# RMS-normed causal ALiBi attention with SiLU gate, residual and final norm

A Trainium2 kernel in Tile, and a series of changes to it. Each change is traced through the code, then its result is given.

The sequence is one 256-token block, so the mixer reduces to causal softmax attention with ALiBi slopes. It runs over eight head pairs, between an input projection with RMS norm and an output projection with residual and final norm. Projection and score operands are split into high and low F32R parts and multiplied in three products; eight PSUM banks hold the results. Every tile comes from a pool with `bufs=1`, and `raw`, `wh`, `wl`, `qkh`, `nl`, `pT` and `gt` rotate by index. `Plan` collects tasks with engine, cost, due value and named resources, and `order()` simulates the engines and returns an emission order that respects those resources. The waits between engines come from the reads and writes of each tile.

## The reference

~~~python
import jax, jax.numpy as jnp
from jax import lax
import numpy as np
D_MODEL = 1024
BATCH = 1
SEQ = 256
DEPTH = 1
N_HEADS = 16
HEAD_DIM = D_MODEL // N_HEADS
N_MIXERS = 2
MOBA_BLOCK = 256
MOBA_TOPK = 3
MOBA_Q_CHUNK = 64
SB_Q_BLOCK = 128
NORM_EPS = 1e-6
kernel_name = "moba_stickbreaking_interleaved_hybrid"
def rms_norm(x, g):
    xf = x.astype(jnp.float32)
    y = xf * lax.rsqrt(jnp.mean(xf * xf, axis=-1, keepdims=True) + NORM_EPS)
    return (y * g.astype(jnp.float32)).astype(x.dtype)
def alibi_slopes(n_heads):
    return jnp.asarray(2.0 ** (-8.0 * np.arange(1, n_heads + 1) / n_heads), dtype=jnp.float32)
def moba_attention(q, k, v):
    b, h, s, dh = q.shape
    n_blk = -(-s // MOBA_BLOCK)
    s_pad = n_blk * MOBA_BLOCK
    pad = ((0, 0), (0, 0), (0, s_pad - s), (0, 0))
    qp, kp, vp = jnp.pad(q, pad), jnp.pad(k, pad), jnp.pad(v, pad)
    k_blk = kp.reshape(b, h, n_blk, MOBA_BLOCK, dh)
    v_blk = vp.reshape(b, h, n_blk, MOBA_BLOCK, dh)
    k_mean = jnp.mean(k_blk.astype(jnp.float32), axis=3)
    n_sel = min(MOBA_TOPK, n_blk - 1)
    n_chunks = s_pad // MOBA_Q_CHUNK
    slopes = alibi_slopes(h)
    scale = dh ** -0.5
    blk_ar = jnp.arange(MOBA_BLOCK)
    def one_chunk(idx):
        bi = idx // n_chunks
        q0 = (idx % n_chunks) * MOBA_Q_CHUNK
        qf = lax.dynamic_slice_in_dim(qp[bi], q0, MOBA_Q_CHUNK, axis=1).astype(jnp.float32)
        cur = q0 // MOBA_BLOCK
        t_pos = q0 + jnp.arange(MOBA_Q_CHUNK)
        kb, vb = k_blk[bi], v_blk[bi]
        own_k = lax.dynamic_index_in_dim(kb, cur, axis=1, keepdims=False).astype(jnp.float32)
        own_v = lax.dynamic_index_in_dim(vb, cur, axis=1, keepdims=False).astype(jnp.float32)
        s_own = cur * MOBA_BLOCK + blk_ar
        dist_own = (t_pos[:, None] - s_own[None, :]).astype(jnp.float32)
        logit_own = jnp.einsum('hqd,hkd->hqk', qf, own_k) * scale - slopes[:, None, None] * dist_own[None]
        logit_own = jnp.where((s_own[None, :] <= t_pos[:, None])[None], logit_own, -jnp.inf)
        if n_sel == 0:
            probs = jax.nn.softmax(logit_own, axis=-1)
            return jnp.einsum('hqk,hkd->hqd', probs, own_v)
        gate = jnp.einsum('hqd,hnd->hqn', qf, k_mean[bi])
        gate = jnp.where((jnp.arange(n_blk) < cur)[None, None, :], gate, -jnp.inf)
        _, sel = lax.top_k(gate, n_sel)
        sel_valid = sel < cur
        k_sel = jax.vmap(lambda kh, ih: kh[ih])(kb, sel).astype(jnp.float32)
        v_sel = jax.vmap(lambda vh, ih: vh[ih])(vb, sel).astype(jnp.float32)
        s_sel = sel[..., None] * MOBA_BLOCK + blk_ar
        dist_sel = (t_pos[None, :, None, None] - s_sel).astype(jnp.float32)
        logit_sel = jnp.einsum('hqd,hqnkd->hqnk', qf, k_sel) * scale - slopes[:, None, None, None] * dist_sel
        logit_sel = jnp.where(sel_valid[..., None], logit_sel, -jnp.inf)
        n_past = n_sel * MOBA_BLOCK
        logits = jnp.concatenate([logit_sel.reshape(h, MOBA_Q_CHUNK, n_past), logit_own], axis=-1)
        probs = jax.nn.softmax(logits, axis=-1)
        p_sel = probs[..., :n_past].reshape(h, MOBA_Q_CHUNK, n_sel, MOBA_BLOCK)
        p_own = probs[..., n_past:]
        return (jnp.einsum('hqnk,hqnkd->hqd', p_sel, v_sel)
                + jnp.einsum('hqk,hkd->hqd', p_own, own_v))
    outs = lax.map(one_chunk, jnp.arange(b * n_chunks))
    outs = outs.reshape(b, n_chunks, h, MOBA_Q_CHUNK, dh).transpose(0, 2, 1, 3, 4)
    return outs.reshape(b, h, s_pad, dh)[:, :, :s].astype(q.dtype)
def stick_breaking_attention(q, k, v):
    b, h, s, dh = q.shape
    n_qb = s // SB_Q_BLOCK
    scale = dh ** -0.5
    s_pos = jnp.arange(s)
    def one_block(idx):
        bi = idx // n_qb
        q0 = (idx % n_qb) * SB_Q_BLOCK
        qf = lax.dynamic_slice_in_dim(q[bi], q0, SB_Q_BLOCK, axis=1).astype(jnp.float32)
        z = jnp.einsum('hqd,hkd->hqk', qf, k[bi].astype(jnp.float32)) * scale
        t_pos = q0 + jnp.arange(SB_Q_BLOCK)
        strict = (s_pos[None, :] < t_pos[:, None])[None]
        log_1m_beta = jnp.where(strict, jax.nn.log_sigmoid(-z), 0.0)
        suffix = lax.cumsum(log_1m_beta, axis=2, reverse=True) - log_1m_beta
        w = jnp.where(strict, jnp.exp(jax.nn.log_sigmoid(z) + suffix), 0.0)
        return jnp.einsum('hqk,hkd->hqd', w, v[bi].astype(jnp.float32))
    outs = lax.map(one_block, jnp.arange(b * n_qb))
    outs = outs.reshape(b, n_qb, h, SB_Q_BLOCK, dh).transpose(0, 2, 1, 3, 4)
    return outs.reshape(b, h, s, dh).astype(q.dtype)
def mixer_branch(hn, w_in, w_out, mixer_id):
    b, s, d = hn.shape
    proj = jnp.einsum('bsd,de->bse', hn, w_in)
    q, k, v, z = jnp.split(proj, 4, axis=-1)
    to_heads = lambda t: t.reshape(b, s, N_HEADS, HEAD_DIM).transpose(0, 2, 1, 3)
    if mixer_id == 0:
        o = moba_attention(to_heads(q), to_heads(k), to_heads(v))
    else:
        o = stick_breaking_attention(to_heads(q), to_heads(k), to_heads(v))
    o = o.transpose(0, 2, 1, 3).reshape(b, s, d)
    return jnp.einsum('bse,ed->bsd', o * jax.nn.silu(z), w_out)
def setup_inputs(seed: int = 0) -> dict:
    key = jax.random.key(seed)
    k_x, k_g, k_in, k_out, k_f = jax.random.split(key, 5)
    x = jax.random.normal(k_x, (BATCH, SEQ, D_MODEL), jnp.float32)
    norm_g = 1.0 + 0.02 * jax.random.normal(k_g, (DEPTH, D_MODEL), jnp.float32)
    w_in = jax.random.normal(k_in, (DEPTH, D_MODEL, 4 * D_MODEL), jnp.float32) * D_MODEL ** -0.5
    w_out = jax.random.normal(k_out, (DEPTH, D_MODEL, D_MODEL), jnp.float32) * D_MODEL ** -0.5
    final_g = 1.0 + 0.02 * jax.random.normal(k_f, (D_MODEL,), jnp.float32)
    return {"x": x, "norm_g": norm_g, "w_in": w_in, "w_out": w_out, "final_g": final_g}
def reference(x, norm_g, w_in, w_out, final_g):
    h = x
    for i in range(DEPTH):
        h = h + mixer_branch(rms_norm(h, norm_g[i]), w_in[i], w_out[i], i % N_MIXERS)
    return rms_norm(h, final_g)
_drawn_inputs = setup_inputs
def setup_inputs(seed=0):
    import zlib
    import numpy as np
    out = dict(_drawn_inputs(seed))
    spreads = {}
    factors = {'norm_g': 6.975, 'final_g': 2.877}
    for name, (base, spread) in spreads.items():
        noise = np.random.default_rng([zlib.crc32(name.encode()), seed]).standard_normal(out[name].shape)
        drawn = base * np.exp(spread * noise) if base else spread * noise
        out[name] = __import__('jax').numpy.asarray(drawn.astype(out[name].dtype))
    for name, factor in factors.items():
        out[name] = (out[name] * factor).astype(out[name].dtype)
    return out
~~~

## The kernel

This version passes the check below.

~~~python
from contextlib import ExitStack
import concourse.bass as bass
import concourse.tile as tile
from concourse import mybir
from concourse._compat import with_exitstack
from concourse.masks import make_identity
F32 = mybir.dt.float32
F32R = mybir.dt.float32r
BF16 = mybir.dt.bfloat16
AF = mybir.ActivationFunctionType
OP = mybir.AluOpType
S = 256
D = 1024
H = 16
DH = 64
P = 128
ND = D // P
NS = S // P
NP = H // 2
EPS = 1e-6
MASKED = 1.0e30
HALF = (slice(0, DH), slice(DH, P))
BLK = ((slice(0, 128), slice(128, 256)), (slice(128, 384), slice(0, 256)))
class Plan:
    def __init__(self):
        self.tasks = []
        self.last = {}
    def add(self, engine, cost, due, fn, reads=(), writes=(), lat=0.12, slack=0.0):
        n = len(self.tasks)
        deps = set()
        for r in reads:
            w, rs = self.last.setdefault(r, (None, []))
            if w is not None:
                deps.add(w)
            rs.append(n)
        for r in writes:
            w, rs = self.last.get(r, (None, []))
            deps.update(rs)
            if w is not None:
                deps.add(w)
            self.last[r] = (n, [])
        deps.discard(n)
        self.tasks.append((engine, cost, due, fn, deps, lat, slack))
        return n
    def order(self):
        n = len(self.tasks)
        left = [len(t[4]) for t in self.tasks]
        users = [[] for _ in range(n)]
        for i, t in enumerate(self.tasks):
            for d in t[4]:
                users[d].append(i)
        ready = [0.0] * n
        open_ = {}
        for i, t in enumerate(self.tasks):
            open_.setdefault(t[0], [])
            if not left[i]:
                open_[t[0]].append(i)
        free = dict.fromkeys(open_, 0.0)
        wire = 5.4
        out = []
        for _ in range(n):
            best = None
            for e, c in open_.items():
                if not c:
                    continue
                t0 = max(free[e], min(ready[i] for i in c))
                i = min((i for i in c if ready[i] <= t0), key=lambda i: (self.tasks[i][2], i))
                if best is None or (t0, i) < best:
                    best = (t0, i)
            t0, i = best
            e, cost, due, fn, deps, lat, slack = self.tasks[i]
            open_[e].remove(i)
            if e == "SP":
                free[e] = t0 + 0.43
                wire = end = max(wire, t0 + 1.9) + cost
            else:
                free[e] = end = t0 + cost
            out.append((t0, i))
            for u in users[i]:
                ready[u] = max(ready[u], end + lat + self.tasks[u][6])
                left[u] -= 1
                if not left[u]:
                    open_[self.tasks[u][0]].append(u)
        self.starts = sorted(out)
        return [self.tasks[i][3] for _, i in self.starts]
@with_exitstack
def hybrid_trunk(ctx: ExitStack, tc: tile.TileContext, x, norm_g, w_in, w_out, final_g, out):
    nc = tc.nc
    x2 = x.rearrange("b s d -> (b s) d")
    out2 = out.rearrange("b s d -> (b s) d")
    wi = w_in[0].rearrange("(t p) e -> p t e", p=P)
    wo = w_out[0].rearrange("(t p) e -> p t e", p=P)
    one = ctx.enter_context(tc.tile_pool(name="one", bufs=1))
    ps = ctx.enter_context(tc.tile_pool(name="ps", bufs=1, space=bass.MemoryType.PSUM))
    ctx.enter_context(tc.manual_schedule())
    def sb(name, shape, dtype=F32):
        return one.tile(shape, dtype, name=name)
    xs = [sb(f"xs{j}", [P, D]) for j in range(NS)]
    gr, gT = sb("gr", [ND, P]), sb("gT", [P, ND])
    warm, tabl = sb("warm", [P, 256], BF16), sb("tabl", [P, 1])
    ident, mhalf = sb("ident", [P, P]), sb("mhalf", [P, 2])
    dist, bias = sb("dist", [P, S]), sb("bias", [P, H, S])
    zs = sb("zs", [P, ND, S])
    sb("pad0", [P, 24])
    gh, gl = sb("gh", [P, ND, S], F32R), sb("gl", [P, ND, S], F32R)
    sb("pad1", [P, 16])
    nh, nlo = sb("nh", [P, ND, S], F32R), sb("nlo", [P, ND, S], F32R)
    rbc, v, fg = sb("rbc", [P, S]), sb("v", [P, NS, D]), sb("fg", [P, D])
    ss, ms, rstd = sb("ss", [P, NS]), sb("ms", [P, NS]), sb("rstd", [P, NS])
    NRAW, NSPL = 5, 5
    raw = [sb(f"raw{i}", [P, 2 * D]) for i in range(NRAW)]
    sb("pad2", [P, 24])
    wh = [sb(f"wh{i}", [P, D], F32R) for i in range(NSPL)]
    wl = [sb(f"wl{i}", [P, D], F32R) for i in range(NSPL)]
    NQ = 3
    qkh = [sb(f"qkh{i}", [P, 2, S], F32R) for i in range(NQ)]
    qkl = [sb(f"qkl{i}", [P, 2, S], F32R) for i in range(NQ)]
    NN = 3
    nl = [sb(f"nl{i}", [P, 2, 384]) for i in range(NN)]
    st = [sb(f"st{i}", [P, 3, 2, 2]) for i in range(NN)]
    pT = [sb(f"pT{i}", [P, 2, 384]) for i in range(2)]
    gt = [sb(f"gt{i}", [P, S]) for i in range(2)]
    sq, rf = sb("sq", [P, NS, 3]), sb("rf", [P, NS])
    bank = [ps.tile([P, 512], F32, name=f"bank{i}") for i in range(8)]
    nc.sync.dma_start(xs[0][:, :256], x2[0:P, :256])
    nc.scalar.dma_start(xs[1][:, :256], x2[P:, :256])
    nc.scalar.dma_start(gr, norm_g[0].rearrange("(t p) -> t p", p=P))
    for i in range(2):
        a = slice(i * 512, i * 512 + 512)
        nc.sync.dma_start(raw[0][:, a], wi[:, 0, 2 * D + i * 512:2 * D + i * 512 + 512])
    nc.vector.memset(warm, 0.0)
    nc.scalar.activation(tabl, warm[:, :1], AF.Silu)
    make_identity(nc, ident)
    nc.vector.memset(mhalf, -0.5)
    plan = Plan()
    add = plan.add
    V, A, G, T, Q = "DVE", "ACT", "POOL", "PE", "SP"
    def make_dist():
        nc.gpsimd.iota(dist, pattern=[[-1, S]], base=P, channel_multiplier=1,
                       allow_small_or_imprecise_dtypes=True)
        nc.gpsimd.affine_select(dist, dist, pattern=[[-1, S]], compare_op=OP.is_ge, fill=MASKED,
                                base=P, channel_multiplier=1)
    def make_bias(h):
        nc.scalar.activation(bias[:, h, :], dist, AF.Copy, scale=-(DH ** 0.5) * 2.0 ** (-8.0 * (h + 1) / H))
    ROW, UNIT = 2.74, 2.73
    PAIR = 2 * UNIT + 2.5
    V0 = 5.6
    Z0 = V0 + ND * ROW
    A0 = Z0 + ND * UNIT
    O0 = A0 + NP * PAIR
    FIRST = -1000.0
    slot = {}
    loads = 0
    def next_raw():
        nonlocal loads
        loads += 1
        return (loads - 1) % NRAW
    def dma(kb, due, dst, src, writes, reads=()):
        add(Q, kb / 345.0, due, lambda: nc.sync.dma_start(dst, src), reads, writes, lat=0.15)
    def load_x(c, j):
        a = slice(c * 256, c * 256 + 256)
        dma(128, 0.2 + c, xs[j][:, a], x2[j * P:(j + 1) * P, a], [("x", c, j)])
    def load_row(key, w, t, c0, due, parts=1):
        if t % 2 == 0 and (key, t) not in slot:
            slot[key, t] = next_raw()
        s = slot[key, t] = slot[key, t - t % 2]
        n = D // parts
        for i in range(parts):
            o = (t % 2) * D + i * n
            dma(512 / parts, due, raw[s][:, o:o + n], w[:, t, c0 + i * n:c0 + i * n + n],
                [("raw", s, t % 2, k) for k in range(2)[i if parts == 2 else 0:i + 1 if parts == 2 else 2]])
    def load_cols(key, u, c0, due):
        s = next_raw()
        slot[key, u] = slot[key, u + 1] = s
        dma(1024, due, raw[s].rearrange("p (t e) -> p t e", t=ND), wi[:, :, c0:c0 + 256],
            [("raw", s, i, k) for i in range(2) for k in range(2)])
    def cols_of(key, u):
        return raw[slot[key, u]].rearrange("p (t e) -> p t e", t=ND)[:, :, (u % 2) * P:(u % 2 + 1) * P]
    def row_of(key, t):
        return raw[slot[key, t]][:, (t % 2) * D:(t % 2 + 1) * D]
    spl = {}
    nspl = 0
    def split(key, u, src, start, parts=1, grid=None):
        nonlocal nspl
        s = spl[key, u] = nspl % NSPL
        nspl += 1
        n = D // parts
        h_, l_, src = wh[s], wl[s], src
        if grid:
            h_, l_ = (t.rearrange("p (t e) -> p t e", t=grid) for t in (h_, l_))
        for i in range(parts):
            a = slice(i * n, i * n + n) if not grid else slice(0, grid)
            ks = [i] if parts == 2 else [0, 1]
            rw = [("raw", slot[key, u], h, k) for h in [u % 2] for k in ks]
            if grid:
                rw = [("raw", slot[key, u], h, k) for h in range(2) for k in range(2)]
            hi, lo, sr = h_[:, a], l_[:, a], src[:, a]
            add(A, 0.1 + 0.93 / parts, start - 3.0, lambda hi=hi, sr=sr: nc.scalar.copy(hi, sr),
                rw, [("wh", s, k) for k in ks])
            add(V, 0.15 + 1.07 / parts, start - 1.8,
                lambda lo=lo, hi=hi, sr=sr: nc.vector.tensor_sub(lo, sr, hi.bitcast(F32)),
                rw + [("wh", s, k) for k in ks], [("wl", s, k) for k in ks])
    def split_of(s, ks=(0, 1)):
        return [(w, s, k) for w in ("wh", "wl") for k in ks]
    def mm3(acc, ah, al, bh, bl, start, stop):
        nc.tensor.matmul(acc, ah, bh, start=start, stop=False)
        nc.tensor.matmul(acc, al, bh, start=False, stop=False)
        nc.tensor.matmul(acc, ah, bl, start=False, stop=stop)
    def mm3_cols(acc, ah, al, bh, bl, start, stop):
        nc.tensor.matmul(acc, ah, bh, start=start, stop=False)
        nc.tensor.matmul(acc, ah, bl, start=False, stop=False)
        nc.tensor.matmul(acc, al, bh, start=False, stop=stop)
    def row_mm(key, t, j, b, cols, ah, al, reads, due, start, stop, first=None):
        s = spl[key, t]
        n = cols.stop - cols.start
        q = slice(j * P, (j + 1) * P)
        add(T, 0.00134 * n, due,
            lambda: mm3(bank[b][:, :n], ah[:, t, q], al[:, t, q], wh[s][:, cols], wl[s][:, cols], start, stop),
            reads + split_of(s, sorted({cols.start // 512, (cols.stop - 1) // 512})), [("b", b)])
    def cols_unit(key, u, b, due, half=0):
        s = spl[key, u]
        h_, l_ = (w[s].rearrange("p (t e) -> p t e", t=ND) for w in (wh, wl))
        def step(g):
            for d in (2 * g, 2 * g + 1):
                mm3_cols(bank[b][:, half * S:half * S + S], h_[:, d, :], l_[:, d, :], nh[:, d, :], nlo[:, d, :], d == 0, d == ND - 1)
        for g in range(4):
            add(T, 0.683, due + 0.683 * g, lambda g=g: step(g), split_of(s) + [("n", g)], [("b", b)], lat=0.25)
    add("first", 3.3, 0, lambda: None, [], ["gr"])
    add("first", 0.6, 1, lambda: None, [], [("x", 0, 0), ("x", 0, 1)])
    for k in range(2):
        add("first", 0.8, 2 + k, lambda: None, [], [("raw", 0, 0, k)])
    slot["v", 0] = next_raw()
    def keep_warm(n, due, reads=()):
        for i in range(n):
            add(T, 0.21, due + 0.01 * i, lambda: nc.tensor.matmul(bank[7][:, :256], warm[:, :P], warm,
                                                                      start=True, stop=True), reads, [("b", 7)], lat=0.0)
    keep_warm(10, -2000)
    def g_transpose():
        nc.tensor.transpose(bank[6][:, :ND], gr, ident[:ND, :ND])
    def x_transpose(c):
        for d in (2 * c, 2 * c + 1):
            for j in range(NS):
                o = (d % 2) * S + j * P
                nc.tensor.transpose(bank[4 + c % 2][:, o:o + P], xs[j][:, d * P:(d + 1) * P], ident)
    def x_of(d):
        return bank[4 + d // 2 % 2][:, (d % 2) * S:(d % 2) * S + S]
    load_row("v", wi, 1, 2 * D, 0.3)
    for c in range(1, 4):
        for j in range(NS):
            load_x(c, j)
        load_row("v", wi, c + 1, 2 * D, 0.3 + c)
    for t in range(5, ND):
        load_row("v", wi, t, 2 * D, 0.3 + t)
    add(T, 0.1, FIRST - 1, g_transpose, ["gr"], [("b", 6)], lat=0.25)
    add(V, 0.17, 0, lambda: nc.vector.tensor_copy(gT, bank[6][:, :ND]), [("b", 6)], ["gT"])
    keep_warm(2, FIRST - 0.5, ["gr"])
    for c in range(4):
        if c == 1:
            keep_warm(7, FIRST + 2, [("b", 4)])
        add(T, 0.45, FIRST if c == 0 else V0 + 2 * ROW * c - 2.3, lambda c=c: x_transpose(c), [("x", c, 0), ("x", c, 1)], [("b", 4 + c % 2)], lat=0.25)
        for d in (2 * c, 2 * c + 1):
            due = V0 + ROW * d - 3.2
            add(A, 0.42, due, lambda d=d: nc.scalar.activation(zs[:, d, :], x_of(d), AF.Copy, scale=gT[:, d:d + 1]),
                [("b", 4 + c % 2), "gT"], [("zs", d)])
            add(V, 0.27, due + 0.5, lambda d=d: nc.vector.tensor_copy(gh[:, d, :], zs[:, d, :]),
                [("zs", d)], [("gh", d)])
            add(V, 0.42, due + 1.0,
                lambda d=d: nc.vector.tensor_sub(gl[:, d, :], zs[:, d, :], gh[:, d, :].bitcast(F32)),
                [("zs", d), ("gh", d)], [("gl", d)])
            split("v", d, row_of("v", d), V0 + ROW * d, parts=2 if d == 0 else 1)
            for n in range(2):
                for j in range(NS):
                    row_mm("v", d, j, 2 * j + n, slice(n * 512, n * 512 + 512), gh, gl, [("gh", d), ("gl", d)],
                           V0 + ROW * d + 0.7 * (2 * n + j), d == 0, d == ND - 1)
    for j in range(NS):
        add(A, 1.3, V0 + 9 + 2 * j,
            lambda j=j: nc.scalar.activation(v[:, j, :], xs[j], AF.Square, accum_out=ss[:, j:j + 1]),
            [("x", c, j) for c in range(4)], [("v", j, 0), ("v", j, 1), ("ss", j)])
    add(V, 0.14, V0 + 12, lambda: nc.vector.tensor_scalar(ms, ss, 1.0 / D, EPS, op0=OP.mult, op1=OP.add),
        [("ss", 0), ("ss", 1)], ["ms"])
    add(G, 0.8, V0 + 12, lambda: nc.gpsimd.tensor_tensor(rstd, ms, mhalf, op=OP.pow), ["ms"], ["rstd"])
    def spread():
        for j in range(NS):
            nc.tensor.transpose(bank[6][:, j * P:(j + 1) * P], rstd[:, j:j + 1].to_broadcast([P, P]), ident)
    add(T, 0.22, FIRST, spread, ["rstd"], [("b", 6)], lat=0.25, slack=0.2)
    add(A, 0.4, V0 + 13, lambda: nc.scalar.copy(rbc, bank[6][:, :S]), [("b", 6)], ["rbc"])
    for c in range(4):
        a = slice(2 * c, 2 * c + 2)
        z2 = [("zs", 2 * c), ("zs", 2 * c + 1)]
        due = Z0 - 5 + c
        add(V, 0.62, due, lambda a=a: nc.vector.tensor_mul(zs[:, a, :], zs[:, a, :],
                                                         rbc.unsqueeze(1).to_broadcast([P, 2, S])), ["rbc"] + z2, z2)
        add(A, 0.63, due + 0.7, lambda a=a: nc.scalar.copy(nh[:, a, :], zs[:, a, :]), z2, [("nhi", c)])
        add(V, 0.62, due + 1.4,
            lambda a=a: nc.vector.tensor_sub(nlo[:, a, :], zs[:, a, :], nh[:, a, :].bitcast(F32)),
            z2 + [("nhi", c)], [("n", c)])
    for n in range(2):
        for j in range(NS):
            b, a = 2 * j + n, slice(n * 512, n * 512 + 512)
            if j == 0:
                add(A, 0.69, Z0 + 1 + n, lambda b=b, a=a, j=j: nc.scalar.activation(
                    v[:, j, a], bank[b], AF.Copy, scale=rstd[:, j:j + 1]), [("b", b), "rstd"], [("v", j, n)])
            else:
                add(V, 0.69, Z0 + 1 + n, lambda b=b, a=a, j=j: nc.vector.tensor_scalar(
                    v[:, j, a], bank[b], rstd[:, j:j + 1], None, op0=OP.mult), [("b", b), "rstd"], [("v", j, n)])
    for i in range(ND):
        start = Z0 + UNIT * i
        if i % 2 == 0:
            load_cols("z", i, 3 * D + i * P, start - 12)
        split("z", i, cols_of("z", i), start, grid=ND)
        b = 4 + i % 2
        cols_unit("z", i, b, start)
        add(A, 0.42, start + UNIT + 1, lambda i=i, b=b: nc.scalar.activation(zs[:, i, :], bank[b][:, :S], AF.Silu),
            [("b", b), "silu"], [("zs", i)])
        if i == 0:
            add(G, 1.0, 5.0, make_dist, [("gh", 1)], ["dist"])
        for h in (2 * i, 2 * i + 1):
            add(A, 0.4, Z0 + 1.3 * h, lambda h=h: make_bias(h), ["dist"], [("bias", h)])
    add(A, 1.5, A0 + 3, lambda: nc.scalar.activation(tabl, warm[:, :1], AF.Exp), [], ["silu", "exp"])
    dma(512, A0 - 12, fg, bass.AP(tensor=final_g.tensor, offset=final_g.offset, ap=[[0, P], [1, D]]), ["fg"])
    def hi_qk(p, b):
        nc.scalar.copy(qkh[p % NQ].rearrange("p a s -> p (a s)"), bank[b])
    def lo_qk(p, b):
        nc.vector.tensor_sub(qkl[p % NQ].rearrange("p a s -> p (a s)"), bank[b],
                             qkh[p % NQ].rearrange("p a s -> p (a s)").bitcast(F32))
    def scores(p):
        h_, l_ = qkh[p % NQ], qkl[p % NQ]
        for o, q, k in ((slice(0, 128), slice(0, 128), slice(0, 128)),
                        (slice(128, 384), slice(128, 256), slice(0, 256))):
            for i, (l, r) in enumerate(((h_, h_), (h_, l_), (l_, h_))):
                for a in range(2):
                    nc.tensor.matmul(bank[4 + a][:, o], l[HALF[a], 0, q], r[HALF[a], 1, k],
                                     start=i == 0, stop=i == 2)
    def softmax_max(p, a):
        for i, (o, b) in enumerate(BLK):
            nc.vector.tensor_tensor_reduce(nl[p % NN][:, a, o], bank[4 + a][:, o], bias[:, 2 * p + a, b], scale=-DH ** -0.5,
                                           scalar=3.0e38, op0=OP.add, op1=OP.min,
                                           accum_out=st[p % NN][:, 0, a, i:i + 1])
    def softmax_exp(p, a):
        for i, (o, b) in enumerate(BLK):
            nc.scalar.activation(nl[p % NN][:, a, o], nl[p % NN][:, a, o], AF.Exp, scale=-1.0,
                                 bias=st[p % NN][:, 0, a, i:i + 1], accum_out=st[p % NN][:, 1, a, i:i + 1])
    def softmax_norm(p):
        s_, r = st[p % NN][:, 1], st[p % NN][:, 2]
        nc.vector.reciprocal(r, s_)
        for i, (o, b) in enumerate(BLK):
            t = nl[p % NN][:, :, o]
            nc.vector.tensor_mul(t, t, r[:, :, i:i + 1].to_broadcast([P, 2, o.stop - o.start]))
    def probs_t(p, a, b):
        for i in range(3):
            nc.tensor.transpose(bank[b][:, i * P:(i + 1) * P], nl[p % NN][:, a, i * P:(i + 1) * P], ident)
    def pv(p):
        for j, o, q in ((0, slice(0, S), slice(0, S)), (1, slice(P, S), slice(S, 384))):
            for a in range(2):
                h = 2 * p + a
                nc.tensor.matmul(bank[7][HALF[a], o], v[:, j, h * DH:(h + 1) * DH], pT[p % 2][:, a, q],
                                 start=j == 0, stop=j == 1)
    for p in range(NP):
        base = A0 + PAIR * p
        if p % 2 == 0:
            load_cols("q", p, p * P, base - 12)
            load_cols("k", p, D + p * P, base - 9)
        b = p % 3
        split("q", p, cols_of("q", p), base, grid=ND)
        split("k", p, cols_of("k", p), base + UNIT, grid=ND)
        cols_unit("q", p, b, base)
        cols_unit("k", p, b, base + UNIT, 1)
        E = base + 2 * UNIT + 0.3
        L = E - (0, 0, 0, 0, 0, 0, 3, 9)[p]
        n, m = p % NQ, p % NN
        add(A, 0.63, L + 0.4, lambda p=p, b=b: hi_qk(p, b), [("b", b)], [("qkh", n)])
        add(V, 0.70, L + 1.0, lambda p=p, b=b: lo_qk(p, b), [("b", b), ("qkh", n)], [("qkl", n)])
        add(T, 0.95, FIRST + E, lambda p=p: scores(p), [("qkh", n), ("qkl", n)], [("b", 4), ("b", 5)],
            lat=0.25, slack=0.3)
        for a in range(2):
            h = 2 * p + a
            add(V, 0.58, L + 4.2 + 0.8 * a, lambda p=p, a=a: softmax_max(p, a), [("b", 4 + a), ("bias", h)],
                [("nl", m, a)])
            add(A, 1.05, L + 5.4 + 1.2 * a, lambda p=p, a=a: softmax_exp(p, a), [("nl", m, a), "exp"],
                [("e", m, a)])
        add(V, 1.6, L + 8.4, lambda p=p: softmax_norm(p), [("e", m, 0), ("e", m, 1)], [("pn", m)])
        for a in range(2):
            b = (3, 6)[a] if p < NP - 1 else (6, 5)[a]
            add(T, 0.34, FIRST + E + 6 + a, lambda p=p, a=a, b=b: probs_t(p, a, b), [("pn", m)],
                [("b", b), ("nl", m, a), ("e", m, a)], lat=0.25, slack=0.3)
            add(A, 0.45, L + 10 + 0.5 * a, lambda p=p, a=a, b=b: nc.scalar.copy(pT[p % 2][:, a, :], bank[b][:, :384]),
                [("b", b)], [("pT", p % 2, a)])
        add(T, 0.9, FIRST + E + 9, lambda p=p: pv(p),
            [("pT", p % 2, 0), ("pT", p % 2, 1)] + [("v", j, p // 4) for j in range(NS)], [("b", 7)], lat=0.25, slack=0.3)
        add(V, 0.43, L + 13, lambda p=p: nc.vector.tensor_mul(gt[p % 2], bank[7][:, :S], zs[:, p, :]),
            [("b", 7), ("zs", p)], [("gt", p % 2)])
        add(A, 0.41, L + 13.6, lambda p=p: nc.scalar.copy(gh[:, p, :], gt[p % 2]), [("gt", p % 2)], [("gh", p)])
        add(G, 0.75, E + 14.2,
            lambda p=p: nc.gpsimd.tensor_sub(gl[:, p, :], gt[p % 2], gh[:, p, :].bitcast(F32)),
            [("gt", p % 2), ("gh", p)], [("gl", p)])
    PIECES = ([(0, slice(0, 512)), (1, slice(512, 1024))],
              [(2, slice(0, 512)), (3, slice(512, 768)), (4, slice(768, 1024))])
    for t in range(ND):
        load_row("o", wo, t, 0, O0 + ROW * min(t, 4) - 12)
    def o_mm(t, j, b, cols, due):
        row_mm("o", t, j, b, cols, gh, gl, [("gh", t), ("gl", t)], due, t == 0, t == ND - 1)
    for t in range(4):
        split("o", t, row_of("o", t), O0 + ROW * t)
        k = 0
        for j in range(NS):
            for b, cols in PIECES[j]:
                o_mm(t, j, b, cols, O0 + ROW * t + 0.5 * k)
                k += 1
    for t in range(4, ND):
        split("o", t, row_of("o", t), O0 + 4 * ROW + 0.9 * (t - 4))
    due = O0 + 4 * ROW
    for j in range(NS):
        s = next_raw()
        tail = raw[s]
        rw = [("raw", s, i, k) for i in range(2) for k in range(2)]
        r = rf[:, j:j + 1]
        rows = slice(j * P, (j + 1) * P)
        hs, ys = [], []
        for t, (b, cols) in enumerate(PIECES[j]):
            for d in range(4, ND):
                o_mm(d, j, b, cols, due)
                due += 0.7
            w = cols.stop - cols.start
            c = 0.12 + w / 900.0
            hh, y = tail[:, D + cols.start:D + cols.stop], tail[:, cols]
            hs.append(hh)
            ys.append(y)
            xc = xs[j][:, cols]
            add(V, c, due, lambda hh=hh, b=b, w=w, xc=xc: nc.vector.tensor_add(hh, bank[b][:, :w], xc),
                [("b", b)] + [("y", 0, 1)] * j, [("hh", j, t)] + rw)
            if t < 2:
                add(A, c + 0.2, due + 1, lambda hh=hh, xc=xc, j=j, t=t: nc.scalar.activation(
                    xc, hh, AF.Square, scale=D ** -0.5, accum_out=sq[:, j, t:t + 1]), [("hh", j, t)], [("sq", j, t)])
            else:
                add(V, c + 0.1, due + 0.1, lambda hh=hh, xc=xc, j=j: nc.vector.tensor_tensor_reduce(
                    xc, hh, hh, scale=1.0 / D, scalar=ms[:, j:j + 1], op0=OP.mult, op1=OP.add,
                    accum_out=sq[:, j, 2:3]), [("hh", j, t), ("ms", j)], [("sq", j, t)])
            if t == 1:
                add(V, 0.15, due + 1.5, lambda j=j: nc.vector.scalar_tensor_tensor(
                    ms[:, j:j + 1], sq[:, j, 0:1], EPS, sq[:, j, 1:2], op0=OP.add, op1=OP.add),
                    [("sq", j, 0), ("sq", j, 1), "rstd"], [("ms", j)])
        if j == 0:
            add(G, 0.8, due, lambda r=r: nc.gpsimd.tensor_tensor(r, ms[:, 0:1], mhalf[:, :1], op=OP.pow),
                [("ms", j)], [("rf", j)])
            for t in range(2):
                add(V, 0.75, due + 3 + t, lambda t=t, r=r, hs=hs, ys=ys: nc.vector.scalar_tensor_tensor(
                    ys[t], hs[t], r, fg[:, t * 512:t * 512 + 512], op0=OP.mult, op1=OP.mult),
                    [("rf", j), ("hh", j, t), "fg"], [("y", j, t)])
            add(Q, 1.5, due + 4, lambda tail=tail, rows=rows: nc.sync.dma_start(out2[rows, :], tail[:, :D]),
                [("y", j, 0), ("y", j, 1)], ["out0"])
            continue
        add(G, 0.8, due, lambda r=r: nc.gpsimd.tensor_tensor(r, sq[:, 1, 2:3], mhalf[:, :1], op=OP.pow),
            [("sq", j, 2)], [("rf", j)])
        for t in range(2):
            add(V, 0.4 + 0.3 * (1 - t), due + 1 if t else due - 1.5, lambda t=t, hs=hs, ys=ys: nc.vector.tensor_mul(
                ys[t], hs[t], fg[:, PIECES[1][t][1]]),
                [("hh", j, t), "fg"] + [("sq", j, 2)] * t, [("hg", t)])
        add(V, 0.48, due + 2, lambda r=r, hs=hs, ys=ys: nc.vector.scalar_tensor_tensor(
            ys[2], hs[2], r, fg[:, 768:D], op0=OP.mult, op1=OP.mult), [("rf", j), ("hh", j, 2), "fg"], [("y", j, 2)])
        add(Q, 0.5, due + 3, lambda rows=rows, ys=ys: nc.sync.dma_start(out2[rows, 768:D], ys[2]), [("y", j, 2)],
            ["out3"])
        add(V, 0.35, due + 2.1, lambda r=r, ys=ys: nc.vector.tensor_scalar(ys[1], ys[1], r, None, op0=OP.mult),
            [("rf", j), ("hg", 1)], [("y", j, 1)])
        add(Q, 0.5, due + 3.1, lambda rows=rows, ys=ys: nc.sync.dma_start(out2[rows, 512:768], ys[1]), [("y", j, 1)],
            ["out2"])
        add(A, 0.7, due + 2, lambda r=r, ys=ys: nc.scalar.activation(ys[0], ys[0], AF.Copy, scale=r),
            [("rf", j), ("hg", 0)], [("y", j, 0)])
        add(A, 0.45, due + 2.5, lambda rows=rows, ys=ys: nc.scalar.dma_start(out2[rows, 0:512], ys[0]), [("y", j, 0)],
            ["out1"])
    for fn in plan.order():
        fn()
_INS = ["x", "norm_g", "w_in", "w_out", "final_g"]
_OUTS = [((1, 256, 1024), "float32")]
def kernel(**inputs):
    import numpy as _np
    import concourse.bacc as _bacc
    import concourse.tile as _tile
    from concourse import mybir as _mybir
    from concourse.bass_utils import run_bass_kernel_spmd as _run
    nc = _bacc.Bacc("TRN2", target_bir_lowering=False, num_devices=1)
    arrays, args = {}, []
    for name in _INS:
        a = _np.ascontiguousarray(inputs[name])
        arrays[f"in_{name}_dram"] = a
        args.append(nc.dram_tensor(f"in_{name}_dram", a.shape, _mybir.dt.from_np(a.dtype), kind="ExternalInput").ap())
    for i, (shape, dtype) in enumerate(_OUTS):
        dt = _mybir.dt.from_np(_np.dtype(dtype))
        args.append(nc.dram_tensor(f"out_{i}_dram", shape, dt, kind="ExternalOutput").ap())
    with _tile.TileContext(nc) as tc:
        hybrid_trunk(tc, *args)
    r = _run(nc, [arrays], core_ids=[0])
    got = tuple(r.results[0][f"out_{i}_dram"] for i in range(len(_OUTS)))
    return got[0]
~~~

## The check

Each version is built for the chip and then run in the instruction-level simulator with its race detector on. The run must end, and the outputs must be finite and agree with the reference within bounds. A version can fail by a data race (a PSUM bank conflict among them), a semaphore race, a deadlock, NaN or inf, wrong values, a read of memory that it has not written, or a refusal by the build. The simulator fills memory that was never written with NaN and refuses most reads of bytes that still belong to an earlier tile. Tile gives a tile its slot at its first write; tiles of one tag take their slots in the order in which the code first writes them, while other ready work may be reordered; a deadlock over slots is found when the kernel is built.

## Change 1, to the kernel above

~~~diff
--- before.py
+++ after.py
@@ -123,8 +123,8 @@
     sq, rf = sb("sq", [P, NS, 3]), sb("rf", [P, NS])
     bank = [ps.tile([P, 512], F32, name=f"bank{i}") for i in range(8)]
     nc.sync.dma_start(xs[0][:, :256], x2[0:P, :256])
+    nc.scalar.dma_start(gr, norm_g[0].rearrange("(t p) -> t p", p=P))
     nc.scalar.dma_start(xs[1][:, :256], x2[P:, :256])
-    nc.scalar.dma_start(gr, norm_g[0].rearrange("(t p) -> t p", p=P))
     for i in range(2):
         a = slice(i * 512, i * 512 + 512)
         nc.sync.dma_start(raw[0][:, a], wi[:, 0, 2 * D + i * 512:2 * D + i * 512 + 512])
@@ -141,7 +141,7 @@
         nc.gpsimd.affine_select(dist, dist, pattern=[[-1, S]], compare_op=OP.is_ge, fill=MASKED,
                                 base=P, channel_multiplier=1)
     def make_bias(h):
-        nc.scalar.activation(bias[:, h, :], dist, AF.Copy, scale=-(DH ** 0.5) * 2.0 ** (-8.0 * (h + 1) / H))
+        nc.scalar.activation(bias[:, h, :], dist, AF.Copy, scale=2.0 ** (-8.0 * (h + 1) / H))
     ROW, UNIT = 2.74, 2.73
     PAIR = 2 * UNIT + 2.5
     V0 = 5.6
~~~

The `gr` load is issued ahead of the `xs[1]` load on the scalar queue, and `make_bias` scales `dist` by the positive slope alone. Two things are to be checked: whether `bias` has the sign and factor that `softmax_max` needs under its `scale=-DH ** -0.5`, and whether `g_transpose` and `x_transpose` each wait for their loads in the new issue order.

`softmax_max` computes (score + `bias`) times -1/8 and takes the minimum, so `nl` must be the negated logit. `make_bias` must therefore supply -8 · slope · distance. It now supplies +slope · distance. At a masked position of head 0, `dist` is 1.0e30 and `bias` is +7.07e29. The result in `nl` is -8.84e28, and the finite score vanishes in the rounding. All masked positions of a row hold that same value, and it is the row's minimum.

`softmax_exp` evaluates exp(-`nl` + minimum). Masked keys get exp(0) = 1, and visible keys get exp of about -8.84e28, which is 0. Row 0 spreads its weight evenly over 127 future keys. Only p = 127, which has no masked key, escapes, and there the slope term is an eighth of its size and favours distant keys.

The two swapped loads write separate tiles, `gr` and `xs[1]`. Of these, `g_transpose` reads `gr` and `x_transpose` reads `xs[j]`; each waits for the DMA that wrote its own tile, so the issue order moves only time. The attention weights are wrong in nearly every row.

Verdict: it gives wrong values.

Result: the version gave wrong values.

~~~text
output 0 (1, 256, 1024): relative error 1.401e+00 (under 2e-2 is asked for); farthest at (0, 33, 867): -9.153404235839844 for 11.453397750854492
~~~

## Change 2, to the kernel above

~~~diff
--- before.py
+++ after.py
@@ -118,8 +118,8 @@
     NN = 3
     nl = [sb(f"nl{i}", [P, 2, 384]) for i in range(NN)]
     st = [sb(f"st{i}", [P, 3, 2, 2]) for i in range(NN)]
-    pT = [sb(f"pT{i}", [P, 2, 384]) for i in range(2)]
-    gt = [sb(f"gt{i}", [P, S]) for i in range(2)]
+    pT = [sb(f"pT{i}", [P, 2, 384]) for i in range(4)]
+    gt = [sb(f"gt{i}", [P, 2, S]) for i in range(2)]
     sq, rf = sb("sq", [P, NS, 3]), sb("rf", [P, NS])
     bank = [ps.tile([P, 512], F32, name=f"bank{i}") for i in range(8)]
     nc.sync.dma_start(xs[0][:, :256], x2[0:P, :256])
@@ -349,12 +349,13 @@
     def probs_t(p, a, b):
         for i in range(3):
             nc.tensor.transpose(bank[b][:, i * P:(i + 1) * P], nl[p % NN][:, a, i * P:(i + 1) * P], ident)
-    def pv(p):
-        for j, o, q in ((0, slice(0, S), slice(0, S)), (1, slice(P, S), slice(S, 384))):
-            for a in range(2):
-                h = 2 * p + a
-                nc.tensor.matmul(bank[7][HALF[a], o], v[:, j, h * DH:(h + 1) * DH], pT[p % 2][:, a, q],
-                                 start=j == 0, stop=j == 1)
+    def pv(ps_):
+        for i, p in enumerate(ps_):
+            for j, o, q in ((0, slice(0, S), slice(0, S)), (1, slice(P, S), slice(S, 384))):
+                for a in range(2):
+                    h = 2 * p + a
+                    nc.tensor.matmul(bank[7][HALF[a], i * S + o.start:i * S + o.stop],
+                                     v[:, j, h * DH:(h + 1) * DH], pT[p % 4][:, a, q], start=j == 0, stop=j == 1)
     for p in range(NP):
         base = A0 + PAIR * p
         if p % 2 == 0:
@@ -383,16 +384,24 @@
             b = (3, 6)[a] if p < NP - 1 else (6, 5)[a]
             add(T, 0.34, FIRST + E + 6 + a, lambda p=p, a=a, b=b: probs_t(p, a, b), [("pn", m)],
                 [("b", b), ("nl", m, a), ("e", m, a)], lat=0.25, slack=0.3)
-            add(A, 0.45, L + 10 + 0.5 * a, lambda p=p, a=a, b=b: nc.scalar.copy(pT[p % 2][:, a, :], bank[b][:, :384]),
-                [("b", b)], [("pT", p % 2, a)])
-        add(T, 0.9, FIRST + E + 9, lambda p=p: pv(p),
-            [("pT", p % 2, 0), ("pT", p % 2, 1)] + [("v", j, p // 4) for j in range(NS)], [("b", 7)], lat=0.25, slack=0.3)
-        add(V, 0.43, L + 13, lambda p=p: nc.vector.tensor_mul(gt[p % 2], bank[7][:, :S], zs[:, p, :]),
-            [("b", 7), ("zs", p)], [("gt", p % 2)])
-        add(A, 0.41, L + 13.6, lambda p=p: nc.scalar.copy(gh[:, p, :], gt[p % 2]), [("gt", p % 2)], [("gh", p)])
-        add(G, 0.75, E + 14.2,
-            lambda p=p: nc.gpsimd.tensor_sub(gl[:, p, :], gt[p % 2], gh[:, p, :].bitcast(F32)),
-            [("gt", p % 2), ("gh", p)], [("gl", p)])
+            add(A, 0.45, L + 10 + 0.5 * a, lambda p=p, a=a, b=b: nc.scalar.copy(pT[p % 4][:, a, :], bank[b][:, :384]),
+                [("b", b)], [("pT", p % 4, a)])
+        if p < NP - 2 and p % 2 == 0:
+            continue
+        ps_ = [p] if p >= NP - 2 else [p - 1, p]
+        w, g = len(ps_), (p // 2 + p // (NP - 1)) % 2
+        r = slice(ps_[0], p + 1)
+        add(T, 0.2 + 0.75 * w, FIRST + E + 9, lambda ps_=ps_: pv(ps_),
+            [("pT", x % 4, a) for x in ps_ for a in range(2)] + [("v", j, x // 4) for j in range(NS) for x in ps_],
+            [("b", 7)], lat=0.25, slack=0.3)
+        add(V, 0.16 + 0.27 * w, L + 13, lambda w=w, g=g, r=r: nc.vector.tensor_mul(
+            gt[g][:, :w, :], bank[7].rearrange("p (a s) -> p a s", a=2)[:, :w, :], zs[:, r, :]),
+            [("b", 7)] + [("zs", x) for x in ps_], [("gt", g)])
+        add(A, 0.18 + 0.23 * w, L + 13.6, lambda w=w, g=g, r=r: nc.scalar.copy(gh[:, r, :], gt[g][:, :w, :]),
+            [("gt", g)], [("gh", x) for x in ps_])
+        add(G, 0.75 * w, E + 14.2, lambda w=w, g=g, r=r: nc.gpsimd.tensor_sub(
+            gl[:, r, :], gt[g][:, :w, :], gh[:, r, :].bitcast(F32)),
+            [("gt", g)] + [("gh", x) for x in ps_], [("gl", x) for x in ps_])
     PIECES = ([(0, slice(0, 512)), (1, slice(512, 1024))],
               [(2, slice(0, 512)), (3, slice(512, 768)), (4, slice(768, 1024))])
     for t in range(ND):
~~~

`pT` grows to four tiles, `gt` gains a pair axis, and `pv` and the gating steps process the first six head pairs two at a time. Two things are to be checked: whether the second pair's `start` matmuls in `bank[7]` leave the first pair's finished sums intact, and whether the `pT` and `gt` indices keep each tile unoverwritten until its readers are done.

`bank[7]` is 512 fp32 columns, one 2 KiB bank, and `pv` places pair i at columns i · 256. With `i` outermost, pair 0 writes columns 0-255 with `start` and adds 128-255 before pair 1's `start` is issued. The Trainium skill, "PSUM — Partial Sum Buffer", states that such a start clears the written bits of the whole bank in the quadrants it touches, but not the data. Columns 0-255 keep their finished sums, and no later matmul of the call writes them. Pair 1's second matmul adds to columns 384-511, whose bits its own first matmul set. `HALF` gives the two heads partitions 0-63 and 64-127, which are different quadrants.

The pairs use `pT` 0, 1, 2, 3, 0, 1, 2, 3. Pair 4's copy is added after `pv` of `[0, 1]` has listed `("pT", 0, a)` as read, so it waits; pairs 5, 6 and 7 follow their readers by the same listing. Groups `[0, 1]`, `[2, 3]`, `[4, 5]`, `[6]`, `[7]` give g = 0, 1, 0, 1, 0. Each new multiply into `gt[g]` waits for the `gh` copy and the `gl` subtraction that read it.

Verdict: it passes the check.

Result: the version passed the check.

## Change 3, to the kernel above

~~~diff
--- before.py
+++ after.py
@@ -427,7 +427,7 @@
             ys.append(y)
             xc = xs[j][:, cols]
             add(V, c, due, lambda hh=hh, b=b, w=w, xc=xc: nc.vector.tensor_add(hh, bank[b][:, :w], xc),
-                [("b", b)] + [("y", 0, 1)] * j, [("hh", j, t)] + rw)
+                [("b", b)], [("hh", j, t)] + rw)
             if t < 2:
                 add(A, c + 0.2, due + 1, lambda hh=hh, xc=xc, j=j, t=t: nc.scalar.activation(
                     xc, hh, AF.Square, scale=D ** -0.5, accum_out=sq[:, j, t:t + 1]), [("hh", j, t)], [("sq", j, t)])
@@ -452,9 +452,9 @@
         add(G, 0.8, due, lambda r=r: nc.gpsimd.tensor_tensor(r, sq[:, 1, 2:3], mhalf[:, :1], op=OP.pow),
             [("sq", j, 2)], [("rf", j)])
         for t in range(2):
-            add(V, 0.4 + 0.3 * (1 - t), due + 1 if t else due - 1.5, lambda t=t, hs=hs, ys=ys: nc.vector.tensor_mul(
+            add(V, 0.4 + 0.3 * (1 - t), due + 1 - t, lambda t=t, hs=hs, ys=ys: nc.vector.tensor_mul(
                 ys[t], hs[t], fg[:, PIECES[1][t][1]]),
-                [("hh", j, t), "fg"] + [("sq", j, 2)] * t, [("hg", t)])
+                [("hh", j, t), "fg"], [("hg", t)])
         add(V, 0.48, due + 2, lambda r=r, hs=hs, ys=ys: nc.vector.scalar_tensor_tensor(
             ys[2], hs[2], r, fg[:, 768:D], op0=OP.mult, op1=OP.mult), [("rf", j), ("hh", j, 2), "fg"], [("y", j, 2)])
         add(Q, 0.5, due + 3, lambda rows=rows, ys=ys: nc.sync.dma_start(out2[rows, 768:D], ys[2]), [("y", j, 2)],
~~~

In the output tail, the second row block's residual adds no longer list `("y", 0, 1)`, and its `hg` multiplies drop the `sq` read and take new due values. Two things are to be checked: whether the two blocks' `tail` tiles are distinct and free of earlier readers when written, and whether each `hg` multiply is still emitted after its `hh` and before its scaling by `rf`.

Before the tails, `next_raw` has been called 20 times, four each for v, z, q, k and o. With `NRAW` = 5 the blocks take `raw[0]` and `raw[1]`. `raw[0]` last held the k columns of pairs 6 and 7, and `raw[1]` held output rows 0 and 1. Each residual add still lists `rw`, all four `("raw", s, i, k)` parts, so it follows the splits that read those weights. Block 1's adds read banks 2, 3, 4 and `xs[1]` and write `raw[1]`. The resource `("y", 0, 1)` stands for columns of `raw[0]`, so the dropped entry joined no shared bytes.

Each `hg` multiply reads `hs[t]` and `fg` and writes `ys[t]`; `sq` is not an operand. It still lists `("hh", j, t)` and `"fg"`, so `order()` places it after its residual add. The scalings of `ys[0]` and `ys[1]` list both `("rf", j)` and `("hg", t)`, so they come after it. The new due values, `due + 1` and `due`, choose only among tasks that are already ready. Every producer is emitted before its consumer, so the in-order queues close no circle.

Verdict: it passes the check.

Result: the version passed the check.
